# A change to a kernel

A Trainium2 kernel in raw Bass. Each change is traced through the code before it is run; then its result is given, and at the end why.

## The inputs

From the reference program:

~~~python
D_MODEL = 1024
BATCH = 1
SEQ = 256
DEPTH = 1
HEAD_DIM = 64
DIL_GROUPS = ((128, 1), (512, 4), (2048, 16))
A_HEADS_PER_GROUP = 4
A_HEADS = A_HEADS_PER_GROUP * len(DIL_GROUPS)
A_OUT = A_HEADS_PER_GROUP * HEAD_DIM
B_HEADS = 4
B_V_DIM = 2 * HEAD_DIM
B_OUT = B_HEADS * B_V_DIM
C_HEADS = 4
C_OUT = C_HEADS * HEAD_DIM
IDX_HEADS = 8
IDX_DIM = 64
TOPK_MAX = 256
D_FF = 2816
NUM_BUCKETS = 32
MAX_DISTANCE = 2048
BIAS_HEADS = A_HEADS + B_HEADS + C_HEADS
Q_BLOCK = 128
RMS_EPS = 1e-6
A_QKV_COLS = 3 * A_HEADS * HEAD_DIM
B_QK_COLS = 4 * B_HEADS * HEAD_DIM
B_V_COLS = B_HEADS * B_V_DIM
C_COLS = C_HEADS * HEAD_DIM + 2 * HEAD_DIM
IDX_COLS = IDX_HEADS * IDX_DIM + IDX_DIM + IDX_HEADS
GATE_COLS = 3 * D_MODEL
N_IN = A_QKV_COLS + B_QK_COLS + B_V_COLS + C_COLS + IDX_COLS + GATE_COLS
CTX_LEN = 256
GRID_W = 64
HY_WIDTH = 512
HY_BANDS = 16
HY_EMB = 2 * HY_BANDS + 1
HY_FILTER_ORDER = 64
HY_DECAY_TARGET = 1e-2
HY_DECAY_SHORT = 0.3
HY_DECAY_LONG = 1.5
def setup_inputs(seed=0):
    out = dict(first_inputs(seed))
    for name, value in second_inputs(seed + 1).items():
        if name != "x":
            out[name + "_2"] = value
    return out
def setup_inputs(seed=0):
    import zlib
    import numpy as np
    out = dict(_drawn_inputs(seed))
    spreads = {}
    factors = {'diff_lambda': 3.464,
     'hy_conv_b_2': 3.187,
     'hy_ffn_b1_2': 4.201,
     'hy_ffn_b2_2': 2.736,
     'hy_freq_2': 7.518,
     'rw_ln_b_2': 7.163}
    for name, (base, spread) in spreads.items():
        noise = np.random.default_rng([zlib.crc32(name.encode()), seed]).standard_normal(out[name].shape)
        drawn = base * np.exp(spread * noise) if base else spread * noise
        out[name] = jnp.asarray(drawn.astype(out[name].dtype))
    for name, factor in factors.items():
        out[name] = (out[name] * factor).astype(out[name].dtype)
    return out
~~~

## The kernel

This version passes the check below. Parts that the changes do not touch are left out, as marked.

~~~python
import math
from contextlib import ExitStack
import concourse.bass as bass
import numpy as np
from concourse import mybir
P = 128
T = 256
TT = T // P
D = 1024
KC = D // P
D_FF = 2816
FC = D_FF // P
HD = 64
# ... lines 14 to 25 left out
RW_WIDTH = 512
# ... lines 27 to 41 left out
        self.src, self.first = [], {}
    def mark(self, name):
        self.first[name] = len(self.src)
# ... lines 45 to 78 left out
class Chain:
    def __init__(self, eng, sem):
        self.eng, self.sem, self.n = eng, sem, 0
    def __call__(self, ins):
        self.n += 1
        ins.then_inc(self.sem, 1)
        self.eng.wait_ge(self.sem, self.n)
    def add(self, ins):
        self.n += 1
        ins.then_inc(self.sem, 1)
    def sync(self):
        self.eng.wait_ge(self.sem, self.n)
# ... lines 91 to 141 left out
    xn, ss, ps = g.xn, g.ss, g.ps
# ... lines 143 to 181 left out
        self.nc, self.g, self.S, self.src, self.xn, self.j = nc, g, S, src, xn, j
# ... lines 183 to 201 left out
        t, half = q // 2, q % 2
# ... lines 203 to 207 left out
        t, half = q // 2, q % 2
# ... lines 209 to 227 left out
    order = [(0, 0), (1, 0), (0, 1), (1, 1)]
    def __init__(self, nc, g, S, src, gain, pair, first):
        self.nc, self.g, self.S, self.src, self.gain, self.pair, self.first = nc, g, S, src, gain, pair, first
    def quarter(self, q, k):
        t, half = self.order[q]
# ... lines 233 to 236 left out
        for q, (t, half) in enumerate(self.order):
# ... lines 238 to 244 left out
        nc, g, S = self.nc, self.g, self.S
# ... lines 246 to 258 left out
        nc, g, S = self.nc, self.g, self.S
# ... lines 260 to 271 left out
def setup_phase(nc, g, I):
    with ExitStack() as ctx:
        S = Sems(nc, ctx, "setup")
        rows = ctx.enter_context(nc.sbuf_tensor("vec_rows", [P, 2, P], F32))
        buckets = ctx.enter_context(nc.sbuf_tensor("buckets", [NUM_BUCKETS, BIAS_HEADS + DIST], F32))
        dmask = ctx.enter_context(nc.sbuf_tensor("dist_mask", [BIAS_HEADS, DIST], F32))
        wide = ctx.enter_context(nc.sbuf_tensor("wide_rows", [12, T], F32))
        dbias = g.dist_bias
        lamv = ctx.enter_context(nc.sbuf_tensor("lam_rows", [P, 4 * HD + 8], F32))
# ... lines 281 to 327 left out
            nc.tensor.transpose(g.ps[:, 1, 0:NB], rows[0:NB, 1, :], g.ident[0:NB, 0:NB]).then_inc(S["cols"], 1)
# ... lines 329 to 352 left out
        S = Sems(nc, ctx, name)
# ... lines 354 to 359 left out
        xt, ps = g.xt2, g.ps
        first = g.stream.first[name]
# ... lines 362 to 494 left out
class Gates:
    def __init__(self, nc, g, S, pr, parts, i0, n):
        self.nc, self.g, self.S, self.pr, self.parts, self.i0, self.n = nc, g, S, pr, parts, i0, n
# ... lines 498 to 528 left out
    def copy_out(self, act, m):
# ... lines 530 to 533 left out
        for t in range(TT):
            ins = self.nc.scalar.activation(self.pr[:, t, c0:c0 + n], self.g.ps[:, 7, 256 * t:256 * t + n], ACT.Copy,
                                            scale=self.g.ss[:, 6 + t:7 + t])
        ins.then_inc(self.S["gate_copied"], 1)
QK_HEADS_A, QK_HEADS_B, QK_HEADS_C = 24, 16, 5
QT_CHUNKS = ([(A_COL + P * i, "qk_gain", 0 if i < 6 else 1) for i in range(12)]
# ... lines 540 to 543 left out
def mixer_phase(nc, g):
    with ExitStack() as ctx:
        S = Sems(nc, ctx, "mix")
        def sb(name, shape):
            return ctx.enter_context(nc.sbuf_tensor(name, shape, F32))
        pr = sb("proj", [P, TT, N_IN])
        ps = g.ps
# ... lines 551 to 553 left out
        with ExitStack() as inner:
# ... lines 555 to 574 left out
            def _(act):
                entry.act(act)
                act.wait_ge(S1["rstd"], 1)
                def copy(k):
                    wait_used(g, act, in0 + k)
                    dst, src = copy_out(k)
                    for t in range(TT):
                        ins = nc.scalar.activation(dst[:, t], src[:, t], ACT.Copy, scale=g.ss[:, 6 + t:7 + t])
                    ins.then_inc(S1["copied"], 1)
# ... lines 584 to 591 left out
def mixer_attention(nc, g, pr, gate0, n_gates):
    with ExitStack() as ctx:
        S = Sems(nc, ctx, "att")
        def sb(name, shape):
            return ctx.enter_context(nc.sbuf_tensor(name, shape, F32))
        ps = g.ps
        qt = sb("qt", [P, len(QT_CHUNKS), T])
        hs = sb("head_sums", [P, TT, 48])
        parts = [ctx.enter_context(nc.sbuf_tensor(f"gate_{part}", [P, 2, WT // 4], F32R)) for part in ("whi", "wlo")]
        gates = Gates(nc, g, S, pr, parts, gate0, n_gates)
        with ExitStack() as inner:
# ... lines 603 to 618 left out
            order = plain + [i for i in range(len(QT_CHUNKS)) if i not in plain]
# ... lines 620 to 686 left out
                    nc.vector.tensor_copy(bias_pairs[:, n], ps[:, 4 + n % 3, :]).then_inc(S1["flipped"], 1)
# ... lines 688 to 736 left out
        S = Sems(nc, ctx, "idx")
        def sb(name, shape):
            return ctx.enter_context(nc.sbuf_tensor(name, shape, F32))
        relu = sb("relu", [P, 2, 2, T])
        wix = sb("wix", [P, TT, IDX_HEADS])
        ps = g.ps
# ... lines 743 to 800 left out
        ch(nc.vector.match_replace(out=wk, in_to_replace=top[:], in_values=src, imm_value=-3e38))
# ... lines 802 to 816 left out
def softmax_units(nc, g, pr, qt, score, keep, gates):
    with ExitStack() as ctx:
        S = Sems(nc, ctx, "sm")
        def sb(name, shape):
            return ctx.enter_context(nc.sbuf_tensor(name, shape, F32))
# ... lines 822 to 825 left out
        ps, o = g.ps, g.o
# ... lines 827 to 860 left out
        def _(pe):
# ... lines 862 to 886 left out
            def outputs(i):
# ... lines 888 to 891 left out
                for j in range(n_turn[u]):
                    for kt in range(t + 1):
# ... lines 894 to 898 left out
                        first = n == 0 if joint else kt == 0
# ... lines 900 to 1034 left out
def column_product(nc, g, pe, i, bank, entry=None):
# ... lines 1036 to 1051 left out
def turn_rows(nc, g, pe, S, src, dst_name, n, bank0=0):
    q = 0
    for t in range(TT):
        for half in range(n // 4):
# ... lines 1056 to 1062 left out
def turned_place(g, dst, q, n, bank0=0):
    t, half = q // (n // 4), q % (n // 4)
    return (dst[:, 4 * half:4 * half + 4, P * t:P * t + P],
            g.ps[:, bank0 + q % 2, :].rearrange("p (k n) -> p k n", k=4))
def turned_hi(nc, g, act, S, pair, dst_name, n, bank0=0):
# ... lines 1068 to 1070 left out
def turned_lo(nc, g, dve, S, pair, dst_name, n, bank0=0):
# ... lines 1072 to 1078 left out
        S = Sems(nc, ctx, "mo")
        def sb(name, shape):
            return ctx.enter_context(nc.sbuf_tensor(name, shape, F32))
        ps, o = g.ps, g.o
# ... lines 1083 to 1261 left out
def token_product(nc, g, pe, lhs, i0, n_tiles, k0=0):
# ... lines 1263 to 1279 left out
    def sb(name, shape):
        return ctx.enter_context(nc.sbuf_tensor(name, shape, F32))
    g.ps = ctx.enter_context(nc.psum_tensor("ps", [P, 8, 512], F32))
# ... lines 1283 to 1288 left out
    g.scale, g.shift = sb("scale", [P, 3, KC]), sb("shift", [P, 3, KC])
# ... lines 1290 to 1311 left out
        def sb(name, shape):
            return mine.enter_context(nc.sbuf_tensor(name, shape, F32))
# ... lines 1314 to 1344 left out
CH = 32
NCH = T // CH
PAIRS = 4
# ... lines 1348 to 1369 left out
class Modulation:
# ... lines 1371 to 1373 left out
        def sb(nm, shape, scope=ctx):
            return scope.enter_context(nc.sbuf_tensor(f"{name}_{nm}", shape, F32))
        self.nc, self.g, self.I, self.S, self.ps = nc, g, I, S, g.ps
# ... lines 1377 to 1382 left out
        self.csil, self.rows = sb("csil", [P, KC, 32]), sb("mod_rows", [P, 2, 256])
# ... lines 1384 to 1398 left out
        I, S = self.I, self.S
# ... lines 1400 to 1420 left out
        S = self.S
# ... lines 1422 to 1437 left out
        S = self.S
# ... lines 1439 to 1441 left out
    def pe(self, pe, k):
        S, ps, mm_, fz = self.S, self.ps, self.nc.tensor.matmul, self.fz
# ... lines 1444 to 1545 left out
        S, nc, g = self.S, self.nc, self.g
# ... lines 1547 to 1550 left out
        S, nc = self.S, self.nc
# ... lines 1552 to 1570 left out
    def pool(self, pool):
        S, tt = self.S, self.nc.gpsimd.tensor_tensor
        ch = Chain(pool, S["pool"])
# ... lines 1574 to 1581 left out
        S, g, ps, v, arg, k2 = self.S, self.g, self.ps, self.nc.vector, self.arg, self.k2
# ... lines 1583 to 1616 left out
        S, g, v = self.S, self.g, self.nc.vector
# ... lines 1618 to 1637 left out
def feature_product(g, nc, pe, S, i0, n_chunks, x, banks=4, after={}):
# ... lines 1639 to 1658 left out
def mix_neighbours(v, ch, dst, src, own, prev, nxt, add=None):
# ... lines 1660 to 1669 left out
class UnitKeys:
    def __init__(self, nc, g, I, S, sb, keys, banks, squares=None):
        self.nc, self.g, self.I, self.S, self.keys, self.banks = nc, g, I, S, keys, banks
        self.squares, self.norm = squares or sb("key_squares", [P, PAIRS, T]), sb("key_norm", [RW_HEADS, 2, T])
        self.sum, self.back = sb("head_sum", [P, PAIRS * RW_HEADS]), sb("head_back", [RW_HEADS, RW_WIDTH])
    def load(self, sp):
        sp.dma_start(self.sum[:], self.I["k_headsum"]).then_inc(self.S["key_consts"], 16)
# ... lines 1677 to 1713 left out
def context_phase(nc, g, I, z):
    with ExitStack() as ctx:
        S = Sems(nc, ctx, "ctx")
        def sb(name, shape):
            return ctx.enter_context(nc.sbuf_tensor(name, shape, F32))
        raw, table = sb("ctx_raw", [P, 9, T]), sb("ctx_table", [P, 1])
# ... lines 1720 to 1740 left out
        def _(act):
# ... lines 1742 to 1744 left out
            def copy_out(k):
                for n in range(2 * k, min(2 * k + 2, 9)):
                    wait_feature(g, act, S, i0, n, 8)
                    nc.scalar.copy(raw[:, n, :], g.ps[:, n % 4, 0:T]).then_inc(S["fcopied"], 1)
# ... lines 1749 to 1786 left out
def project_phase(nc, g, I, z, zh, yh):
    with ExitStack() as ctx:
        S = Sems(nc, ctx, "proj2")
        def sb(name, shape):
            return ctx.enter_context(nc.sbuf_tensor("pj_" + name, shape, F32))
        raw = sb("raw", [P, 4, T])
# ... lines 1793 to 1796 left out
        ps, hs = g.ps, g.hs
# ... lines 1798 to 1811 left out
        def _(pe):
            mm_ = nc.tensor.matmul
# ... lines 1814 to 1853 left out
        def _(act):
            def copy_out(k):
                for n in (2 * k, 2 * k + 1):
# ... lines 1857 to 1859 left out
                    nc.scalar.copy(raw[:, n % 4, :], ps[:, n % banks, 0:T]).then_inc(S["fcopied"], 1)
                if k == 5:
                    act.wait_ge(S["zturn"], 1)
                    for t in range(TT):
                        nc.scalar.copy(zt[:, t], ps[:, 4 + t, :]).then_inc(S["zt"], 1)
# ... lines 1865 to 1874 left out
        def _(dve):
# ... lines 1876 to 1888 left out
            def multiply(h):
                cols = slice(T * h, T * h + T)
# ... lines 1891 to 1897 left out
                v.tensor_tensor(ys[:, 2:4, cols], ys[:, 2:4, cols], cross[:, 2:4], ALU.add).then_inc(S["ys"], 1)
# ... lines 1899 to 1925 left out
def recurrence_phase(nc, g, I, z, store, ctx_only, name):
    with ExitStack() as ctx:
        def sb(n, shape):
            return ctx.enter_context(nc.sbuf_tensor(f"{name}_{n}", shape, F32))
        ar, bk = sb("ar", [P, PAIRS, 2, T]), sb("bk", [P, PAIRS, 2, T])
        tok = sb("tok", [P, 3, TT, RW_WIDTH])
        pc = sb("pc", [P, PAIRS, NCH])
        part = {"tm": sb("tm", [P, NCH, PAIRS, HD]), "rm": sb("rm", [P, NCH, PAIRS, HD])}
        if not ctx_only:
            part |= {"g1": sb("g1", [P, PAIRS, T]), "g2": sb("g2", [P, TT, RW_HEADS, P])}
# ... lines 1936 to 1940 left out
def recurrence_inputs(nc, g, I, z, ar, bk, tok, pc, store, part, st, ctx_only, name, d):
    with ExitStack() as ctx:
        S = Sems(nc, ctx, name + "i")
        def sb(nm, shape):
            return ctx.enter_context(nc.sbuf_tensor(f"{name}i_{nm}", shape, F32))
# ... lines 1946 to 1949 left out
        ps, kk = g.ps, g.kk
        turn0 = 2 if d else 6
        before = States(nc, g, S, store, part, st, ctx_only, 0) if d else None
# ... lines 1953 to 1960 left out
        first, last = (CH - 1, 0) if d else (0, CH - 1)
# ... lines 1962 to 1992 left out
        def _(act):
# ... lines 1994 to 2003 left out
            nc.scalar.activation(grown[:], cum[:], ACT.Exp, scale=DECAY).then_inc(S["exp"], 1)
            nc.scalar.activation(shrunk[:], cum[:], ACT.Exp, scale=-DECAY).then_inc(S["exp"], 1)
            nc.scalar.activation(pc[:], chunked(cum[:])[:, :, :, last], ACT.Exp, scale=DECAY).then_inc(S["exp"], 1)
            q = 0
            for j in range(d, 4):
                for t in range(TT):
                    act.wait_ge(S["tokturn"], q + 1)
                    dst = store["v"][:, t, :] if j == 0 else tok[:, j - 1, t, :]
                    nc.scalar.copy(dst, ps[:, turn0 + q % 2, :]).then_inc(S["tokcopy"], 1)
# ... lines 2013 to 2032 left out
        def _(dve):
# ... lines 2034 to 2057 left out
            ch.add(v.tensor_copy(chunked(ar[:, :, 0, :])[:, :, :, first], chunked(kk[:])[:, :, :, first]))
            v.tensor_tensor(chunked(ar[:, :, 0, :])[:, :, :, later], chunked(kk[:])[:, :, :, later],
                            chunked(grown[:])[:, :, :, sooner], ALU.mult).then_inc(S["ready"], 1)
            move_state()
            dve.wait_ge(S["exp"], 2)
            ch.sync()
            v.tensor_tensor(bk[:, :, 0, :], rated[:], shrunk[:], ALU.mult).then_inc(S["bk"], 1)
            move_state()
            dve.wait_ge(S["keys"], 1)
            ch(v.tensor_tensor(bk[:, :, 1, :], keys[:], shrunk[:], ALU.mult))
            move_state()
            dve.wait_ge(S["exp"], 3)
            dve.wait_ge(S["ready"], 2)
            v.tensor_tensor(chunked(ebk[:, 1]), chunked(bk[:, :, 1, :]), pc[:].unsqueeze(3).to_broadcast([P, PAIRS, NCH, CH]),
                            ALU.mult).then_inc(S["ready"], 1)
            if not ctx_only:
                ch(v.tensor_tensor(ar[:, :, 1, :], r, grown[:], ALU.mult))
            if d and not ctx_only:
# ... lines 2076 to 2082 stand in the diff
            return ctx.enter_context(nc.sbuf_tensor(f"{name}c_{nm}", shape, F32))
        S = Sems(nc, ctx, name + "c")
        ps, v = g.ps, nc.vector
# ... lines 2086 to 2130 stand in the diff
            def by_chunks(out, hs, left, right):
# ... lines 2132 to 2146 stand in the diff
                                for e in range(2):
# ... lines 2148 to 2154 stand in the diff
                                        mm = mm_(out[:, 64:96], bb[:, 0], a[:, 0], start=True, stop=True)
                                    elif kind == 1:
                                        mm = mm_(out[:, 64:128], bb[:, 0], a[:, 0:2], start=True, stop=True)
# ... lines 2158 to 2352 stand in the diff
        self.nc, self.g, self.S, self.store, self.part, self.st, self.ctx_only, self.d = nc, g, S, store, part, st, ctx_only, d
        self.moves = NCH if ctx_only else NCH - 1
    def chunk(self, n):
        return NCH - 1 - n if self.d else n
    def pe_step(self, pe, n):
        nc, S, st, ps, part = self.nc, self.S, self.st, self.g.ps, self.part
        k = self.chunk(n)
        pe.wait_ge(S["state"], n + 1)
        if n < self.moves:
            for pr in range(PAIRS):
                for par in range(2):
                    lo = HD * par
                    o0 = 256 * (n % 2) + pr * HD
                    mm = nc.tensor.matmul(ps[lo:lo + HD, 6, o0:o0 + HD], part["tm"][lo:lo + HD, k, pr],
                                          st[lo:lo + HD, n, pr], start=True, stop=True)
            mm.then_inc(S["moved"], 1)
        if self.ctx_only:
# ... lines 2370 to 2372 left out
        for par in range(2):
            h = 2 * pr_of + par
            nc.tensor.matmul(ps[:, par, 256 * of_t + HD * pr_of:256 * of_t + HD * pr_of + HD], part["g2"][:, of_t, 4 * (pr_of // 2) + 2 * par + pr_of % 2],
                             self.store["v"][:, of_t, HD * h:HD * h + HD], start=n == 0, stop=False, skip_group_check=True)
        for pr in range(PAIRS):
            for par in range(2):
                lo = HD * par
                mm = nc.tensor.matmul(ps[CH * c:CH * c + CH, par, 256 * t + HD * pr:256 * t + HD * pr + HD],
                                      part["g1"][lo:lo + HD, pr, CH * k:CH * k + CH], st[lo:lo + HD, n, pr],
# ... lines 2382 to 2389 left out
    def dve_step(self, dve, n):
        dve.wait_ge(self.S["moved"], n + 1)
        dst = self.store["carry"][:, self.d] if n == NCH - 1 else self.st[:, n + 1]
        o0 = 256 * (n % 2)
        self.nc.vector.tensor_tensor(dst, self.g.ps[:, 6, o0:o0 + 256].rearrange("p (c e) -> p c e", e=HD),
                                     self.part["rm"][:, self.chunk(n)], ALU.add).then_inc(self.S["state"], 1)
# ... lines 2396 to 2407 left out
        S = Sems(nc, ctx, name + "s")
# ... lines 2409 to 2433 left out
def merge_phase(nc, g, I, z, yh, store):
    with ExitStack() as ctx:
        S = Sems(nc, ctx, "mg")
        def sb(name, shape):
            return ctx.enter_context(nc.sbuf_tensor("mg_" + name, shape, F32))
# ... lines 2439 to 2448 left out
        ps, v = g.ps, nc.vector
# ... lines 2450 to 2476 left out
        def _(pe):
            mm_ = nc.tensor.matmul
# ... lines 2479 to 2528 left out
        def _(act):
# ... lines 2530 to 2542 left out
            nc.scalar.copy(g.xt2[0][:, 0:4], yh[:]).then_inc(S["yh_hi"], 1)
# ... lines 2544 to 2546 left out
            for t in range(TT):
                nc.scalar.copy(*branch_rows(0, t)).then_inc(S["yt_hi"], 1)
            split_hi(nc, g, act, out0 + 1)
            def hi(q):
                act.wait_ge(S["mt_turned"], q + 1)
                nc.scalar.copy(*turned_mixed(0, q)).then_inc(S["mt_hi"], 1)
# ... lines 2553 to 2657 left out
def router_phase(nc, g, I, xet, mt, aff):
    with ExitStack() as ctx:
        S = Sems(nc, ctx, "rt")
        def sb(name, shape):
            return ctx.enter_context(nc.sbuf_tensor("rt_" + name, shape, F32))
# ... lines 2663 to 2669 left out
        ps, v = g.ps, nc.vector
        gain, shift = g.scale[:, 2, :], g.shift[:, 2, :]
        zero = g.xquarter[:].rearrange("p a n -> p (a n)")
# ... lines 2673 to 2681 left out
        def _(pe):
# ... lines 2683 to 2702 left out
            pe.wait_ge(S["slots"], 1)
# ... lines 2704 to 2717 left out
        def _(act):
            act.wait_ge(S["turned"], 1)
            for k in range(4, 8):
                ins = nc.scalar.activation(xt[:, k], ps[:, k // 2, T * (k % 2):T * (k % 2) + T], ACT.Identity,
                                           scale=gain[:, k:k + 1], bias=shift[:, k:k + 1])
# ... lines 2723 to 2728 left out
            for t in range(TT):
                nc.scalar.copy(xn_hi[:, t], g.xn[:, t]).then_inc(S["xn_hi"], 1)
        @block.gpsimd
        def _(pool):
            nc.gpsimd.memset(zero, 0.0).then_inc(S["zeroed"], 1)
# ... lines 2734 to 2738 left out
        def _(dve):
# ... lines 2740 to 2753 left out
            v.tensor_tensor(aff[:], aff[:], st[:, :, 3:4].to_broadcast([P, TT, NE]), ALU.mult).then_inc(S["aff"], 1)
# ... lines 2755 to 2758 left out
            v.tensor_tensor(sel[:, 0], sel[:, 0], sel[:, 2], ALU.mult).then_inc(S["slots"], 1)
# ... lines 2760 to 2762 left out
            for t in range(TT):
                v.tensor_tensor(pick[:, t], mt[:, t].unsqueeze(2).to_broadcast([P, NE, CAP]),
                                iota[:].unsqueeze(1).to_broadcast([P, NE, CAP]), ALU.is_equal).then_inc(S["pick"], 1)
# ... lines 2766 to 2769 left out
def expert_phase(nc, g, I, xet, mt, aff, out_dram):
    with ExitStack() as ctx:
        S = Sems(nc, ctx, "ex")
        def sb(name, shape):
            return ctx.enter_context(nc.sbuf_tensor("ex_" + name, shape, F32))
# ... lines 2775 to 2781 left out
        ps, v = g.ps, nc.vector
# ... lines 2783 to 2788 left out
        def _(sp):
            for n in range(EX_LATE, NE * TPE, 2):
# ... lines 2791 to 2793 left out
                if n == ER:
                    sp.dma_start(post[:], g.post_dram[0:1, 1].to_broadcast([P, D])).then_inc(S["post"], 16)
# ... lines 2796 to 2800 left out
        def _(pe):
            mm_ = nc.tensor.matmul
            def expert(e):
# ... lines 2804 to 2819 left out
                for c in range(4):
                    cols = hid[:].rearrange("s (p h) -> s h p", h=4)[:, c, :]
# ... lines 2822 to 2861 left out
        def _(dve):
# ... lines 2863 to 2883 left out
            for t in range(TT):
# ... lines 2885 to 2888 left out
                bank = ps[:, 2 * t:2 * t + 2, :].rearrange("p b n -> p (b n)")
                ch(v.scalar_tensor_tensor(tmp[:, t], bank, ss[:, 4 + t:5 + t], post[:], ALU.mult, ALU.mult))
                v.tensor_tensor(g.x[:, t], g.x[:, t], tmp[:, t], ALU.add).then_inc(S["done"], 1)
def second_block(nc, g, I, out_dram, dump=None):
    with ExitStack() as ctx:
        def sb(name, shape):
            return ctx.enter_context(nc.sbuf_tensor(name, shape, F32))
# ... lines 2896 to 2936 left out
def constants_2():
# ... lines 2938 to 2942 left out
    blk16 = i // 16 == j // 16
    masks = []
# ... lines 2945 to 2949 left out
    blkmask = p[:, None] // CH == p[None, :] // CH
# ... lines 2951 to 3011 left out
~~~

## The check

Each version is built for the chip and then run in the instruction-level simulator with its race detector on. The run must end, and the outputs must be finite and agree with the reference within bounds. A version can fail by a data race, a semaphore race, a deadlock, NaN or inf, wrong values, a read of memory that it has not written, or a refusal by the build. The simulator fills memory that was never written with NaN and refuses most reads of bytes that still belong to an earlier tile. The race detector takes semaphore waits and drains, with what follows from them, as order. Queue order serves between TensorE's matmuls and transposes, except in the row-tile case below; on another engine it does not order a compute instruction's write after an earlier compute instruction's read, whatever the distance. It also counts as data races, when nothing orders them, two engines on one PSUM bank and 32-partition quadrant, reads included; two matmuls from different row tiles of one tiling mode into one bank and quadrant; and two Pool instructions in which different Q7 cores both read or both write the same 16 partitions, the cores being counted from each operand's start partition. A wait on an engine's compute instruction covers its earlier compute instructions. Most reads of SBUF or PSUM bytes last written under another tensor's name are refused, padding included.

## Change 1, to the kernel above

~~~diff
--- before.py
+++ after.py
@@ -2076,7 +2076,8 @@
                 before.dve_outputs(dve)
             if not ctx_only:
                 dve.wait_ge(S["keys_kept"], 1)
-CHUNK_ROUNDS = 10
+CHUNK_ROUNDS = 13
+BEHIND = 6
 def recurrence_chunks(nc, g, ar, bk, tok, pc, store, part, ctx_only, name, d):
     with ExitStack() as ctx:
         def sb(nm, shape):
@@ -2086,45 +2087,59 @@
         tm, rm, vtok = part["tm"], part["rm"], store["v"]
         n_raw = 96 if ctx_only else 160
         wide = HD if ctx_only else HD + CH
-        raw = sb("raw", [P, 2, 4, 5 * CH])
-        off = sb("off", [P, 2, 4, CH])
-        spread = sb("spread", [P, 2, 2, 4, P])
-        factor = sb("factor", [P, 2, 4, CH])
-        flipped = sb("flipped", [P, 2, 3, 4, CH])
-        addend, two = sb("addend", [P, 2, 2, 4, CH]), sb("two", [P, 2, 2, 4, CH])
-        yt3 = sb("yt3", [P, 2, 4, CH])
-        f1, coupled, ftil = (sb(nm, [P, 2, 4, wide]) for nm in ("f1", "coupled", "ftil"))
-        km = coupled[:, :, :, 0:HD]
-        g2c = None if ctx_only else sb("g2c", [P, 2, 4, CH])
+        its = [(t, h4) for t in range(TT) for h4 in range(2)]
+        NQ = len(its)
+        raw = sb("raw", [P, NQ, 4, 5 * CH])
+        off = sb("off", [P, NQ, 4, CH])
+        both = sb("both", [P, NQ, 8 * P])
+        front = sb("front", [P, NQ, 12 * CH])
+        pair = sb("pair", [P, NQ, 2, 4, CH])
         eye = g.pat[:, 0:CH]
-        its = [(t, h4) for t in range(TT) for h4 in range(2)]
-        by_dve = [3, 2, 2, 2, 1, 0, 0, 1, 1 if ctx_only else 2, 1 if ctx_only else 2]
+        RAW, SPREAD, FLIPPED, TWO, LOW3, FTIL, KM = 1, 2, 4, 6, 7, 8, 9
+        G2 = KM if ctx_only else KM + 1
+        KEPT, HIGH, YT3, FACTOR, F1, COUPLED, RM = 2, 3, 6, 7, 8, 9, 10
         block = ctx.enter_context(nc.Block(no_gpsimd_drain=True))
+        def by_heads(x):
+            return x.rearrange("p (h n) -> p h n", h=4)
+        def spread(q):
+            return both[:, q].rearrange("p (k h n) -> p k h n", k=2, h=4)
+        def factor(q):
+            return by_heads(both[:, q, 0:P])
+        def coupled(q):
+            return by_heads(both[:, q, P:P + 4 * wide])
+        def ftil(q):
+            return by_heads(both[:, q, 4 * P:4 * P + 4 * wide])
+        def flipped(q):
+            return front[:, q].rearrange("p (k c j) -> p k c j", k=3, c=4)
+        def f1(q):
+            return by_heads(front[:, q, 0:4 * wide])
+        def yt3(q):
+            return pair[:, q, 0]
+        def g2c(q):
+            return pair[:, q, 1]
         def order():
-            for it in range(0, len(its), 2):
-                for r in range(CHUNK_ROUNDS):
-                    for j in range(2):
-                        yield its[it + j], r, it + j
+            for step in range(CHUNK_ROUNDS + BEHIND):
+                for q in range(len(its)):
+                    r = step - BEHIND * (q // 2)
+                    if 0 <= r < CHUNK_ROUNDS:
+                        yield q, r
         def group(i):
             return slice(CH * i, CH * i + CH)
-        def evacuated(n, r):
-            return (n // 2) * sum(by_dve) + sum(by_dve[:r])
         def head_columns(h4, hs):
             h = 4 * h4 + 2 * (hs % 2) + hs // 2
             return slice(HD * h, HD * h + HD)
-        def bank(h4, r):
-            return 4 * h4 + 3 - r % 2
-        def spread_mask(x, n):
-            return x.rearrange("p (c j) -> p c j", c=4).unsqueeze(1).to_broadcast([P, n, 4, CH])
-        def spread_places(s, r):
+        def bank(q, r):
+            return ps[:, 2 * q + (r + 1) % 2, :]
+        def own(q):
+            return ps[:, 2 * q:2 * q + 2, :].rearrange("p e (k n) -> p (e k) n", k=2)
+        def by_chunk(q):
+            return ps[:, 2 * q:2 * q + 2, :].rearrange("p b (c n) -> p (b c) n", c=2)
+        def slots(q, r):
+            return by_heads(bank(q, r)[:, 0:4 * wide])
+        def spread_places(q, r):
             first, k0, n = {1: (0, 0, 8), 2: (P, 0, 8), 3: (P, 1, 4)}[r]
-            return (ps[:, bank(s, r), first:first + CH * n].rearrange("p (m j) -> p m j", j=CH),
-                    spread[:, s].rearrange("p k m (c j) -> p (k m) c j", c=4)[:, 4 * k0:4 * k0 + n])
-        def spread_low(s, r):
-            packed, places = spread_places(s, r)
-            n, rows = packed.shape[1], slice(0, HD)
-            mask = g.blkmask[rows, 0:HD].rearrange("p (c j) -> p c j", c=2).unsqueeze(1).to_broadcast([HD, n, 2, CH])
-            return v.tensor_tensor(places[rows, :, 0:2], packed[rows].unsqueeze(2).to_broadcast([HD, n, 2, CH]), mask, ALU.mult)
+            return (bank(q, r)[:, first:first + CH * n].rearrange("p (m j) -> p m j", j=CH),
+                    both[:, q].rearrange("p (m c j) -> p m c j", m=8, c=4)[:, 4 * k0:4 * k0 + n])
         @block.tensor
         def _(pe):
             mm_ = nc.tensor.matmul
@@ -2132,15 +2147,10 @@
                 for c in range(4):
                     mm = mm_(out[group(c), wide * hs:wide * hs + wide], left[group(c)], right[group(c)], start=True, stop=True)
                 return mm
-            for (t, h4), r, n in order():
-                s, out = h4, ps[:, bank(h4, r), :]
-                if r or n >= 2:
-                    pe.wait_ge(S[f"evacuated{h4}"], evacuated(n, r))
-                if 1 <= r <= 4:
-                    pe.wait_ge(S[f"spread_high{h4}"], 4 * (n // 2) + r)
+            for q, r in order():
+                (t, h4), out = its[q], bank(q, r)
+                by_dve, by_act = S[f"by_dve{q}"], S[f"by_act{q}"]
                 if r == 0:
-                    if n >= 2:
-                        pe.wait_ge(S[f"rm_copied{h4}"], n // 2)
                     for k in range(2):
                         for kind in range(2 if ctx_only else 3):
                             for c in range(4):
@@ -2148,7 +2158,7 @@
                                     half, pr = slice(HD * e, HD * e + HD), 2 * h4 + k
                                     tok_c = slice(P * t + CH * c, P * t + CH * c + CH)
                                     a, bb = ar[half, pr, :, tok_c], bk[half, pr, :, tok_c]
-                                    out = ps[group(c), 4 * h4 + e, 256 * k:256 * k + n_raw]
+                                    out = ps[group(c), 2 * q + e, 256 * k:256 * k + n_raw]
                                     if kind == 0:
                                         mm = mm_(out[:, 0:64], a[:, 0], bb[:, 0:2], start=True, stop=True)
                                     elif ctx_only:
@@ -2158,195 +2168,194 @@
                                     else:
                                         mm = mm_(out[:, 128:160], bb[:, 1], a[:, 1], start=True, stop=True)
                 elif r == 1:
-                    a16, b16 = raw[:, s, :, 0:CH], raw[:, s, :, 2 * CH:3 * CH]
+                    pe.wait_ge(by_dve, SPREAD)
+                    pe.wait_ge(by_act, KEPT)
+                    a16, b16 = raw[:, q, :, 0:CH], raw[:, q, :, 2 * CH:3 * CH]
                     for hs in range(4):
-                        mm_(out[group(hs), 0:P], b16[:, hs], spread[:, s, 0, hs], start=True, stop=True)
+                        mm_(out[group(hs), 0:P], b16[:, hs], spread(q)[:, 0, hs], start=True, stop=True)
                     for hs in range(4):
-                        mm_(out[group(hs), P:2 * P], a16[:, hs], spread[:, s, 1, hs], start=True, stop=True)
+                        mm_(out[group(hs), P:2 * P], a16[:, hs], spread(q)[:, 1, hs], start=True, stop=True)
                     for hs in range(4):
-                        mm = mm_(out[group(hs), 2 * P:3 * P], eye, spread[:, s, 1, hs], start=True, stop=True)
+                        mm = mm_(out[group(hs), 2 * P:3 * P], eye, spread(q)[:, 1, hs], start=True, stop=True)
                 elif r == 2:
-                    a2, b2, yt1 = flipped[:, s, 0], flipped[:, s, 1], flipped[:, s, 2]
+                    pe.wait_ge(by_dve, FLIPPED)
+                    pe.wait_ge(by_act, HIGH + 0)
+                    a2, b2, yt1 = flipped(q)[:, 0], flipped(q)[:, 1], flipped(q)[:, 2]
                     for c in range(4):
-                        mm_(out[group(c), 0:P], yt1[:, c], spread[:, s, 0, c], start=True, stop=True)
+                        mm_(out[group(c), 0:P], yt1[:, c], spread(q)[:, 0, c], start=True, stop=True)
                     for c in range(4):
-                        mm_(out[group(c), P:2 * P], a2[:, c], spread[:, s, 1, c], start=True, stop=False)
+                        mm_(out[group(c), P:2 * P], a2[:, c], spread(q)[:, 1, c], start=True, stop=False)
                     for c in range(4):
                         mm_(out[group(c), P:2 * P], eye, g.ident[:], start=False, stop=True)
                     for c in range(4):
-                        mm = mm_(out[group(c), 2 * P:3 * P], b2[:, c], spread[:, s, 0, c], start=True, stop=True)
+                        mm = mm_(out[group(c), 2 * P:3 * P], b2[:, c], spread(q)[:, 0, c], start=True, stop=True)
                 elif r == 3:
-                    y2, b4 = two[:, s, 0], two[:, s, 1]
+                    pe.wait_ge(by_dve, TWO)
+                    pe.wait_ge(by_act, HIGH + 1)
+                    y2, b4 = pair[:, q, 0], pair[:, q, 1]
                     for hs in range(4):
-                        mm_(out[group(hs), 0:P], y2[:, hs], spread[:, s, 0, hs], start=True, stop=True)
+                        mm_(out[group(hs), 0:P], y2[:, hs], spread(q)[:, 0, hs], start=True, stop=True)
                     for hs in range(4):
-                        mm_(out[group(hs), P:2 * P], b4[:, hs], spread[:, s, 1, hs], start=True, stop=False)
+                        mm_(out[group(hs), P:2 * P], b4[:, hs], spread(q)[:, 1, hs], start=True, stop=False)
                     for hs in range(4):
                         mm = mm_(out[group(hs), P:2 * P], eye, g.ident[:], start=False, stop=True)
                 elif r == 4:
+                    pe.wait_ge(by_dve, LOW3)
+                    pe.wait_ge(by_act, YT3)
                     for c in range(4):
-                        mm = mm_(out[group(c), 0:P], yt3[:, s, c], spread[:, s, 1, c], start=True, stop=True)
+                        mm = mm_(out[group(c), 0:P], yt3(q)[:, c], spread(q)[:, 1, c], start=True, stop=True)
                 elif r == 5:
+                    pe.wait_ge(by_act, FACTOR)
                     if not ctx_only:
-                        pe.wait_ge(S[f"joined{h4}"], n // 2 + 1)
+                        pe.wait_ge(S["joined"], q + 1)
                     for hs in range(4):
-                        right = tok[:, 1, t, head_columns(h4, hs)] if ctx_only else f1[:, s, hs]
-                        mm = by_chunks(out, hs, factor[:, s, hs], right)
+                        right = tok[:, 1, t, head_columns(h4, hs)] if ctx_only else f1(q)[:, hs]
+                        mm = by_chunks(out, hs, factor(q)[:, hs], right)
                 elif r == 6:
-                    pe.wait_ge(S[f"f1_copied{h4}"], n // 2 + 1)
+                    pe.wait_ge(by_act, F1)
                     for hs in range(4):
-                        mm = by_chunks(out, hs, off[:, s, hs], f1[:, s, hs])
+                        mm = by_chunks(out, hs, off[:, q, hs], f1(q)[:, hs])
                 elif r == 7:
-                    pe.wait_ge(S[f"coupled{h4}"], n // 2 + 1)
+                    pe.wait_ge(by_act, COUPLED)
                     for hs in range(4):
-                        mm = by_chunks(out, hs, factor[:, s, hs], coupled[:, s, hs])
+                        mm = by_chunks(out, hs, factor(q)[:, hs], coupled(q)[:, hs])
                 elif r == 8:
+                    pe.wait_ge(by_dve, FTIL)
                     for hs in range(4):
-                        mm = by_chunks(out, hs, raw[:, s, hs, CH:2 * CH], ftil[:, s, hs])
+                        mm = by_chunks(out, hs, raw[:, q, hs, CH:2 * CH], ftil(q)[:, hs])
                 else:
+                    if r == 9:
+                        pe.wait_ge(by_dve, G2)
+                    elif r == 11:
+                        pe.wait_ge(by_act, RM)
+                    else:
+                        pe.wait_ge(S[f"pe{q}"], r)
                     for k in range(2):
-                        for moved in (True, False):
-                            for c in range(4):
-                                for e in range(2):
-                                    hs, rows, half = 2 * e + k, group(c), slice(HD * e, HD * e + HD)
-                                    cols, out = head_columns(h4, hs), ps[half, 4 * h4 + c, :]
-                                    if moved:
-                                        mm = mm_(out[:, 96 * k:96 * k + wide], tok[rows, 0, t, cols], ftil[rows, s, hs], start=True, stop=True)
-                                    else:
-                                        mm = mm_(out[:, 192 + HD * k:192 + HD * k + HD], km[rows, s, hs], vtok[rows, t, cols],
-                                                 start=True, stop=True)
-                mm.then_inc(S[f"pe{h4}"], 1)
+                        for c in ((0, 2), (1, 3))[(r + 1) % 2]:
+                            for e in range(2):
+                                hs, rows, out = 2 * e + k, group(c), by_chunk(q)[HD * e:HD * e + HD, c]
+                                cols = head_columns(h4, hs)
+                                if r < 11:
+                                    mm = mm_(out[:, HD * k:HD * k + HD], coupled(q)[rows, hs, 0:HD], vtok[rows, t, cols], start=True, stop=True)
+                                else:
+                                    mm = mm_(out[:, 96 * k:96 * k + wide], tok[rows, 0, t, cols], ftil(q)[rows, hs], start=True, stop=True)
+                mm.then_inc(S[f"pe{q}"], 1)
             if not ctx_only:
-                pe.wait_ge(S["g2_spread"], len(its))
-        def slots(h4, r):
-            return ps[:, bank(h4, r), 0:4 * wide].rearrange("p (h n) -> p h n", h=4)
+                pe.wait_ge(S["g2_spread"], NQ)
         @block.scalar
         def _(act):
-            for (t, h4), r, n in order():
-                if r in (4, 7, 8):
+            nc.scalar.activation(pair[:, :, 1], eye.unsqueeze(1).unsqueeze(1).to_broadcast([P, NQ, 4, CH]), ACT.Copy, scale=-1.0
+                                 ).then_inc(S["minus"], 1)
+            over, edge = (slice(0, 16), 0) if d else (slice(16, CH), CH - 1)
+            for q, r in order():
+                (t, h4), done = its[q], S[f"by_act{q}"]
+                if r in (7, 8, 9, 11, 12):
                     continue
-                b, s = 4 * h4, h4
+                act.wait_ge(S[f"pe{q}"], r + 1)
                 if r == 0:
-                    act.wait_ge(S["zeros"], 1)
-                    act.wait_ge(S[f"evacuated{h4}"], evacuated(n, 0) + 1)
+                    act.wait_ge(S["zeros"], q + 1)
+                    act.wait_ge(S[f"by_dve{q}"], RAW)
                     for c in range(4):
-                        ins = nc.scalar.copy(spread[group(c), s, 1, :, group(c)], raw[group(c), s, :, 2 * CH:3 * CH])
-                    ins.then_inc(S[f"spread_high{h4}"], 1)
-                    continue
-                if r < 4:
-                    packed, places = spread_places(s, r)
-                    act.wait_ge(S[f"pe{h4}"], CHUNK_ROUNDS * (n // 2) + r + 1)
+                        ins = nc.scalar.copy(spread(q)[group(c), 1, :, group(c)], raw[group(c), q, :, 2 * CH:3 * CH])
+                    ins.then_inc(done, 1)
+                    act.wait_ge(S[f"by_dve{q}"], SPREAD)
+                    ins = nc.scalar.activation(off[:, q, :, over], own(q)[:, :, over], ACT.Copy,
+                                               scale=g.masks[:, d, 160 + edge:161 + edge])
+                elif r <= 3:
+                    packed, places = spread_places(q, r)
                     for c in (2, 3):
                         ins = nc.scalar.copy(places[group(c), :, c], packed[group(c)])
-                    ins.then_inc(S[f"spread_high{h4}"], 1)
-                    continue
-                if r == 5:
-                    act.wait_ge(S[f"pe{h4}"], CHUNK_ROUNDS * (n // 2) + 6)
-                    nc.scalar.copy(f1[:, s], slots(h4, r)).then_inc(S[f"f1_copied{h4}"], 1)
+                    if r == 3:
+                        ins.then_inc(done, 1)
+                        act.wait_ge(S[f"by_dve{q}"], LOW3)
+                        ins = nc.scalar.copy(yt3(q).rearrange("p c j -> p (c j)"), bank(q, r)[:, 0:P])
+                elif r == 4:
+                    ins = nc.scalar.copy(both[:, q, 0:P], bank(q, r)[:, 0:P])
+                elif r == 5:
+                    ins = nc.scalar.copy(front[:, q, 0:4 * wide], bank(q, r)[:, 0:4 * wide])
                 elif r == 6:
-                    act.wait_ge(S[f"pe{h4}"], CHUNK_ROUNDS * (n // 2) + 7)
-                    nc.scalar.copy(coupled[:, s], slots(h4, r)).then_inc(S[f"coupled{h4}"], 1)
+                    ins = nc.scalar.copy(both[:, q, P:P + 4 * wide], bank(q, r)[:, 0:4 * wide])
                 else:
-                    act.wait_ge(S[f"evacuated{h4}"], evacuated(n + 2, 0))
-                    nc.scalar.copy(rm[:, 4 * t:4 * t + 4, 2 * h4:2 * h4 + 2],
-                                   ps[:, b:b + 4, 192:320].rearrange("p c (k e) -> p c k e", k=2)).then_inc(S[f"rm_copied{h4}"], 1)
-            act.wait_ge(S["rm_copied0"], 2)
-            act.wait_ge(S["rm_copied1"], 2)
+                    ins = nc.scalar.copy(rm[:, 4 * t:4 * t + 4, 2 * h4:2 * h4 + 2],
+                                         by_chunk(q)[:, :, 0:P].rearrange("p c (k e) -> p c k e", k=2))
+                ins.then_inc(done, 1)
         @block.gpsimd
         def _(pool):
-            tt, copy = nc.gpsimd.tensor_tensor, nc.gpsimd.tensor_copy
-            def expand(n):
-                t, s = its[n]
-                pool.wait_ge(S[f"evacuated{s}"], evacuated(n, 1))
-                tt(addend[:, s, 0], raw[:, s, :, 0:CH], eye.unsqueeze(1).to_broadcast([P, 4, CH]), ALU.add
-                   ).then_inc(S[f"expanded{s}"], 1)
-                if not ctx_only:
-                    if n >= 2:
-                        pool.wait_ge(S[f"evacuated{s}"], evacuated(n - 2, 8))
-                    kt = tok[:, 1, t, 256 * s:256 * s + 256].rearrange("p (k e n) -> p e k n", k=2, e=2)
-                    copy(f1[:, s, :, 0:HD].rearrange("p (e k) n -> p e k n", e=2), kt)
-                    copy(f1[:, s, :, HD:wide], raw[:, s, :, 96:128]).then_inc(S[f"joined{s}"], 1)
-            def expand_g2(n):
-                t, h4 = its[n]
-                pool.wait_ge(S[f"evacuated{h4}"], evacuated(n, 9))
-                for hs in range(4):
-                    ins = tt(part["g2"][:, t, 4 * h4 + hs].rearrange("p (c j) -> p c j", c=4), g2c[:, h4, hs].unsqueeze(1).to_broadcast([P, 4, CH]),
-                             g.blkmask[:].rearrange("p (c j) -> p c j", c=4), ALU.mult)
-                ins.then_inc(S["g2_spread"], 1)
-            nc.gpsimd.memset(spread[:, :, 1], 0.0).then_inc(S["zeros"], 1)
-            expand(0)
-            expand(1)
+            tt, copy, zero = nc.gpsimd.tensor_tensor, nc.gpsimd.tensor_copy, nc.gpsimd.memset
+            for q in range(NQ):
+                zero(off[:, q], 0.0)
+                zero(both[:, q, 4 * P:8 * P], 0.0).then_inc(S["zeros"], 1)
+            for q in range(NQ):
+                pool.wait_ge(S[f"by_dve{q}"], RAW)
+                tt(pair[:, q, 0], raw[:, q, :, 0:CH], eye.unsqueeze(1).to_broadcast([P, 4, CH]), ALU.add
+                   ).then_inc(S["expanded"], 1)
+            if not ctx_only:
+                for q, (t, h4) in enumerate(its):
+                    pool.wait_ge(S[f"pe{q}"], 3)
+                    kt = tok[:, 1, t, 256 * h4:256 * h4 + 256].rearrange("p (k e n) -> p e k n", k=2, e=2)
+                    copy(f1(q)[:, :, 0:HD].rearrange("p (e k) n -> p e k n", e=2), kt)
+                    copy(f1(q)[:, :, HD:wide], raw[:, q, :, 96:128]).then_inc(S["joined"], 1)
             for pr in range(PAIRS):
                 tt(tm[:, :, pr], g.ident2[:].unsqueeze(1).to_broadcast([P, NCH, HD]),
                    pc[:, pr].unsqueeze(2).to_broadcast([P, NCH, HD]), ALU.mult).then_inc(S["diagonal"], 1)
             if not ctx_only:
-                expand_g2(0)
-                expand_g2(1)
-            expand(2)
-            expand(3)
-            if not ctx_only:
-                expand_g2(2)
-                expand_g2(3)
+                for q, (t, h4) in enumerate(its):
+                    pool.wait_ge(S[f"by_dve{q}"], G2)
+                    tt(part["g2"][:, t, 4 * h4:4 * h4 + 4].rearrange("p h (c j) -> p h c j", c=4),
+                       g2c(q).unsqueeze(2).to_broadcast([P, 4, 4, CH]),
+                       g.blkmask[:].rearrange("p (c j) -> p c j", c=4).unsqueeze(1).to_broadcast([P, 4, 4, CH]),
+                       ALU.mult).then_inc(S["g2_spread"], 1)
         @block.vector
         def _(dve):
-            ch = Chain(dve, S["dve"])
-            for s in range(2):
-                ch(v.tensor_scalar(addend[:, s, 1], eye.unsqueeze(1).to_broadcast([P, 4, CH]), -1.0, None, ALU.mult))
-            for (t, h4), r, n in order():
-                b, s = 4 * h4, h4
-                if not by_dve[r]:
+            def spread_low(q, r):
+                packed, places = spread_places(q, r)
+                n, rows = packed.shape[1], slice(0, HD)
+                mask = g.blkmask[rows, 0:HD].rearrange("p (c j) -> p c j", c=2).unsqueeze(1).to_broadcast([HD, n, 2, CH])
+                return v.tensor_tensor(places[rows, :, 0:2], packed[rows].unsqueeze(2).to_broadcast([HD, n, 2, CH]), mask, ALU.mult)
+            for q, r in order():
+                (t, h4), done = its[q], S[f"by_dve{q}"]
+                if r in (4, 5, 6, 9, 10, 11):
                     continue
-                dve.wait_ge(S[f"pe{h4}"], CHUNK_ROUNDS * (n // 2) + r + 1)
-                done = S[f"evacuated{h4}"]
-                flat = ps[:, bank(h4, r), :]
+                dve.wait_ge(S[f"pe{q}"], r + 1)
                 if r == 0:
-                    own = ps[:, b:b + 2, :].rearrange("p e (k n) -> p (e k) n", k=2)
-                    v.tensor_tensor(raw[:, s, :, 0:n_raw], own[:, :, 0:n_raw], g.masks[:, d, 0:n_raw].unsqueeze(1).to_broadcast([P, 4, n_raw]),
+                    v.tensor_tensor(raw[:, q, :, 0:n_raw], own(q)[:, :, 0:n_raw], g.masks[:, d, 0:n_raw].unsqueeze(1).to_broadcast([P, 4, n_raw]),
                                     ALU.mult).then_inc(done, 1)
-                    v.tensor_tensor(spread[:, s, 0].rearrange("p h (c j) -> p h c j", c=4),
-                                    own[:, :, 0:CH].unsqueeze(2).to_broadcast([P, 4, 4, CH]),
-                                    spread_mask(g.blk16[:, d], 4), ALU.mult).then_inc(done, 1)
-                    ins = v.tensor_tensor(off[:, s], own[:, :, 0:CH], g.masks[:, d, 160:192].unsqueeze(1).to_broadcast([P, 4, CH]), ALU.mult)
+                    ins = v.tensor_tensor(spread(q)[:, 0].rearrange("p h (c j) -> p h c j", c=4),
+                                          own(q)[:, :, 0:CH].unsqueeze(2).to_broadcast([P, 4, 4, CH]),
+                                          g.blk16[:, d].rearrange("p (c j) -> p c j", c=4).unsqueeze(1).to_broadcast([P, 4, 4, CH]), ALU.mult)
                 elif r == 1:
-                    spread_low(s, r).then_inc(done, 1)
-                    dve.wait_ge(S[f"spread_high{h4}"], 4 * (n // 2) + 2)
-                    ins = v.tensor_tensor(flipped[:, s], flat[:, 0:3 * P].rearrange("p (k c j) -> p k c j", k=3, c=4),
+                    spread_low(q, r).then_inc(done, 1)
+                    dve.wait_ge(S[f"by_act{q}"], HIGH)
+                    ins = v.tensor_tensor(flipped(q), bank(q, r)[:, 0:3 * P].rearrange("p (k c j) -> p k c j", k=3, c=4),
                                           g.pat[:, 64:160].rearrange("p (k j) -> p k j", k=3).unsqueeze(2).to_broadcast([P, 3, 4, CH]), ALU.add)
                 elif r == 2:
-                    dve.wait_ge(S[f"expanded{h4}"], n // 2 + 1)
-                    spread_low(s, r).then_inc(done, 1)
-                    dve.wait_ge(S[f"spread_high{h4}"], 4 * (n // 2) + 3)
-                    ins = v.tensor_tensor(two[:, s].rearrange("p k h j -> p (k h j)"), flat[:, 0:2 * P],
-                                          addend[:, s].rearrange("p k h j -> p (k h j)"), ALU.add)
+                    spread_low(q, r).then_inc(done, 1)
+                    dve.wait_ge(S[f"by_act{q}"], HIGH + 1)
+                    dve.wait_ge(S["expanded"], q + 1)
+                    dve.wait_ge(S["minus"], 1)
+                    flat = pair[:, q].rearrange("p k h j -> p (k h j)")
+                    ins = v.tensor_tensor(flat, bank(q, r)[:, 0:2 * P], flat, ALU.add)
                 elif r == 3:
-                    spread_low(s, r).then_inc(done, 1)
-                    dve.wait_ge(S[f"spread_high{h4}"], 4 * (n // 2) + 4)
-                    ins = v.tensor_copy(yt3[:, s].rearrange("p c j -> p (c j)"), flat[:, 0:P])
-                elif r == 4:
-                    ins = v.tensor_copy(factor[:, s].rearrange("p h j -> p (h j)"), flat[:, 0:P])
+                    ins = spread_low(q, r)
                 elif r == 7:
-                    ins = v.tensor_tensor(ftil[:, s], slots(h4, r), f1[:, s], ALU.add)
+                    ins = v.tensor_tensor(ftil(q), slots(q, r), f1(q), ALU.add)
                 elif r == 8:
                     kt = tok[:, 2, t, 256 * h4:256 * h4 + 256].rearrange("p (k e n) -> p e k n", k=2, e=2)
-                    ins = v.tensor_tensor(km[:, s].rearrange("p (e k) n -> p e k n", e=2),
-                                          slots(h4, r)[:, :, 0:HD].rearrange("p (e k) n -> p e k n", e=2), kt, ALU.add)
+                    ins = v.tensor_tensor(coupled(q)[:, :, 0:HD].rearrange("p (e k) n -> p e k n", e=2),
+                                          slots(q, r)[:, :, 0:HD].rearrange("p (e k) n -> p e k n", e=2), kt, ALU.add)
                     if not ctx_only:
                         ins.then_inc(done, 1)
-                        if n >= 2:
-                            dve.wait_ge(S["g2_spread"], n - 1)
-                        ins = v.tensor_tensor(g2c[:, s], slots(h4, r)[:, :, HD:wide], raw[:, s, :, 128:160], ALU.add)
+                        ins = v.tensor_tensor(g2c(q), slots(q, r)[:, :, HD:wide], raw[:, q, :, 128:160], ALU.add)
                 else:
-                    if n < 2:
-                        dve.wait_ge(S["diagonal"], PAIRS)
+                    dve.wait_ge(S["diagonal"], PAIRS)
                     part_tm = tm[:, 4 * t:4 * t + 4, 2 * h4:2 * h4 + 2]
-                    out = ps[:, b:b + 4, 0:192].rearrange("p c (k n) -> p c k n", k=2)
+                    out = by_chunk(q)[:, :, 0:192].rearrange("p c (k n) -> p c k n", k=2)
                     ins = v.tensor_tensor(part_tm, out[:, :, :, 0:HD], part_tm, ALU.add)
                     if not ctx_only:
-                        ins.then_inc(done, 1)
-                        own = slice(P * t, P * t + P)
-                        ins = v.tensor_tensor(part["g1"][:, 2 * h4:2 * h4 + 2, own].rearrange("p k (c j) -> p k c j", c=4),
-                                              ps[:, b:b + 4, 0:192].rearrange("p c (k n) -> p k c n", k=2)[:, :, :, HD:wide],
-                                              ar[:, 2 * h4:2 * h4 + 2, 1, own].rearrange("p k (c j) -> p k c j", c=4), ALU.add)
+                        own_t = slice(P * t, P * t + P)
+                        ins = v.tensor_tensor(part["g1"][:, 2 * h4:2 * h4 + 2, own_t].rearrange("p k (c j) -> p k c j", c=4),
+                                              out.rearrange("p c k n -> p k c n")[:, :, :, HD:wide],
+                                              ar[:, 2 * h4:2 * h4 + 2, 1, own_t].rearrange("p k (c j) -> p k c j", c=4), ALU.add)
                 ins.then_inc(done, 1)
 class States:
     def __init__(self, nc, g, S, store, part, st, ctx_only, d):
~~~

### Trace

1. Hunks in order.
- Constants: `CHUNK_ROUNDS` 10→13, new `BEHIND = 6`.
- Buffers: per-`s` tiles become per-`q` tiles (`NQ` = 4): `raw`, `off`, `both`, `front`, `pair`. `spread`/`factor`/`coupled`/`ftil` alias `both`, `flipped`/`f1` alias `front`, and `yt3`/`g2c` alias `pair`.
- `order()`: now staggered. Banks become 2q and 2q+1.
- PE: waits on `by_dve{q}` and `by_act{q}`; the last products are split into rounds 9 to 12.
- ACT: writes -eye, `spread`, `off`, `yt3`, `factor`, `f1`, `coupled`, `rm`.
- Pool: zeroes, then an `expanded` loop, a `joined` loop, the diagonal, then `g2`.
- DVE: `raw`, `spread`, `flipped`, `pair`, `ftil`, `km`, `g2c`, `tm`, `g1`.

2. Space. New bytes per partition: `raw` 10240, `off` 2048, `both` 16384, `front` 6144, `pair` 4096, total 38912. Old, with `wide` = 96: 5120+1024+8192+1024+3072+2048+2048+1024+9216+1024 = 33792. Growth is 5120 B. The other tiles' shapes are partly left out, so no total can be formed.

3. Do the DVE counts match the constants? r0 gives 1, 2 (`RAW`, `SPREAD`); r1 gives 3, 4 (`FLIPPED` = 4); r2 gives 5, 6 (`TWO`); r3 gives 7 (`LOW3`); r7 gives 8 (`FTIL`); r8 gives 9, and 10 without `ctx_only` (`G2` = `KM + 1`); with `ctx_only`, `G2` = 9. They match.

4. ACT counts: r0 gives 1, 2 (`KEPT`); r1 gives 3 (`HIGH`); r2 gives 4; r3 gives 5, 6 (`YT3`); r4 gives 7; r5 gives 8; r6 gives 9; r10 gives 10 (`RM`). They match.

5. Bank sharing in rounds 0 to 3. In r0, e selects the row tile and also the bank 2q+e, so two row tiles never share a bank. DVE reads `own(q)` twice; ACT reads it for `off` only after `act.wait_ge(S[f"by_dve{q}"], SPREAD)`. In r1 to r3, DVE's `spread_low` reads rows 0–63 and ACT reads rows 64–127, which are different quadrants. The Trainium skill (PSUM) says different quadrants of one bank run clean. DVE's full read in r1 follows `HIGH`, and ACT's full read in r3 follows `LOW3`. Closed.

6. Aliases. `factor` overwrites `both[0:128]` after pe ≥ 5, and the last reader of spread 0 is PE r3. `coupled` (128:512) is written after pe ≥ 7. `ftil` (512:896) is written after pe ≥ 8, and PE r4 was the last reader of spread 1. `f1` overlays `flipped`, and Pool's write waits for `S[f"pe{q}"]` ≥ 3, the end of r2. `yt3` is written after pe ≥ 4, when PE r3 has read `pair`. `km` is written after pe ≥ 9, past r7's read of `coupled`. No unordered pair appears.

7. Rounds 9 to 12. `by_chunk` places c = 0, 1 in bank 2q and c = 2, 3 in bank 2q+1. r9 runs c = 0, 2 and r10 runs c = 1, 3 after `pe.wait_ge(S[f"pe{q}"], r)` with r = 10, which r9's increment supplies. r11 follows `RM`, and ACT's copy for it waited for pe ≥ 11. r12 waits for pe ≥ 12. So row tiles sharing a bank are separated by semaphore waits.

8. `off` is zeroed by Pool before each `zeros` increment, and ACT waits for q+1. ACT then writes only the `over` columns, scaled by one mask column. Whether that column equals the old mask depends on the definition of `g.masks`, which is left out. The operand is a [P, 1] SBUF scale, which is legal.

9. Engine progress under `order()`. Step s yields r = s − 6·(q//2). For s = 0 to 5 only q = 0, 1 run, with r = s. At s = 6 come (0,6), (1,6), (2,0), (3,0). All of PE, ACT and DVE walk this order.

10. First trips: PE runs (0,0), (1,0). DVE writes `raw` for q = 0 and 1, so `by_dve0` and `by_dve1` reach `RAW`. Pool's `expanded` loop passes its first two trips and `expanded` = 2. DVE at (0,2) needs `expanded` ≥ 1 and at (1,2) needs 2: both met. `minus` is set at the start of ACT. Rounds 3 and 4 of q = 0, 1 need only DVE and ACT, and so proceed.

11. Can Pool fill `f1` in time for r5? Without `ctx_only`, PE at step 5, (0,5), issues `pe.wait_ge(S["joined"], q + 1)`, so it needs `joined` ≥ 1. Pool's stream is first the complete loop `for q in range(NQ): pool.wait_ge(S[f"by_dve{q}"], RAW)`, and only then the loop that increments `joined`. The third trip, q = 2, waits for `by_dve2` ≥ 1.

12. Who raises `by_dve2`? Only DVE at (2,0), after `dve.wait_ge(S[f"pe{q}"], r + 1)`, that is `pe2` ≥ 1. That increment comes from PE's (2,0) at step 6, which stands in PE's stream after (0,5) at step 5. PE holds at (0,5) for `joined`; Pool holds at q = 2 for `by_dve2`; DVE needs `pe2`. The cycle PE → Pool → DVE → PE is closed on every schedule.

13. Does anything else increment `joined`? The only increment is on the `copy(f1(q)[:, :, HD:wide], ...)` line in the second Pool loop. Old code ran `expand(n)`, doing both jobs for one n, with items 0 and 1 first. The split into two full loops, combined with `BEHIND` = 6, loses that.

14. With `ctx_only`, PE skips the `joined` wait, so (0,5) needs only `FACTOR`, and step 6 is reached. That variant gets through. The branches under `not ctx_only` (`g1`, `g2`, States outputs) show the other variant is used, although its call site is left out.

15. Pool's remaining work: the diagonal follows the `joined` loop, and DVE waits for it only at r12. The `g2` write has three free dimensions, all operands in SBUF. Nothing there is met before the stall.

16. Weighing: counts, aliases and bank use close. The mask column and total space cannot be seen. The stall at PE (0,5) is certain in the full recurrence. The forecast is a deadlock, with PE waiting for `joined` ≥ 1 and Pool for `by_dve2` ≥ 1.

Verdict before the run: it deadlocks (chance of passing: 3 in 100).

### Result

The version deadlocked.

~~~text
DeadlockException: Deadlock detected!
simulate(): machine quiescent with 68 timeline(s) still parked — deadlock:
  core 0 I-12996: parked on SemWait { wait: SyncWait { sync_type: semaphore, id: 243, ant_name: Some("rl0c_joined"), wait_mode: sem_ge_imm, wait_value: Some(1), wait_reg: None }, receive_overhead_ns: 29 }
  core 0 I-13663: parked on SemWait { wait: SyncWait { sync_type: semaphore, id: 239, ant_name: Some("rl0c_pe0"), wait_mode: sem_ge_imm, wait_value: Some(6), wait_reg: None }, receive_overhead_ns: 8 }
[cut]
~~~

## Trying a fix

Steps 11 and 12 found this: `rl0c_joined` ≥ 1 is PE's wait at (0, 5), and `rl0c_pe0` ≥ 6 is ACT's behind it. The cut text hides Pool's wait. Pool must raise `joined` for q = 0, 1 before waiting for `by_dve2`.

~~~diff
--- before.py
+++ after.py
@@ -2286,14 +2286,16 @@
                 zero(off[:, q], 0.0)
                 zero(both[:, q, 4 * P:8 * P], 0.0).then_inc(S["zeros"], 1)
-            for q in range(NQ):
-                pool.wait_ge(S[f"by_dve{q}"], RAW)
-                tt(pair[:, q, 0], raw[:, q, :, 0:CH], eye.unsqueeze(1).to_broadcast([P, 4, CH]), ALU.add
-                   ).then_inc(S["expanded"], 1)
-            if not ctx_only:
-                for q, (t, h4) in enumerate(its):
-                    pool.wait_ge(S[f"pe{q}"], 3)
-                    kt = tok[:, 1, t, 256 * h4:256 * h4 + 256].rearrange("p (k e n) -> p e k n", k=2, e=2)
-                    copy(f1(q)[:, :, 0:HD].rearrange("p (e k) n -> p e k n", e=2), kt)
-                    copy(f1(q)[:, :, HD:wide], raw[:, q, :, 96:128]).then_inc(S["joined"], 1)
+            for q0 in range(0, NQ, 2):
+                for q in (q0, q0 + 1):
+                    pool.wait_ge(S[f"by_dve{q}"], RAW)
+                    tt(pair[:, q, 0], raw[:, q, :, 0:CH], eye.unsqueeze(1).to_broadcast([P, 4, CH]), ALU.add
+                       ).then_inc(S["expanded"], 1)
+                if not ctx_only:
+                    for q in (q0, q0 + 1):
+                        t, h4 = its[q]
+                        pool.wait_ge(S[f"pe{q}"], 3)
+                        kt = tok[:, 1, t, 256 * h4:256 * h4 + 256].rearrange("p (k e n) -> p e k n", k=2, e=2)
+                        copy(f1(q)[:, :, 0:HD].rearrange("p (e k) n -> p e k n", e=2), kt)
+                        copy(f1(q)[:, :, HD:wide], raw[:, q, :, 96:128]).then_inc(S["joined"], 1)
             for pr in range(PAIRS):
                 tt(tm[:, :, pr], g.ident2[:].unsqueeze(1).to_broadcast([P, NCH, HD]),
~~~

Pool now needs only `pe0` and `pe1` at 3, reached at step 2, to raise `joined` to 2 before step 5. The second pair needs `RAW` from step 6 and `pe` at 3 from step 8, ahead of (2, 5) at step 11; the diagonal then precedes r12 at step 12. Counts keep their q order and no tile grows. The main risk is a second fault behind the stall, such as the mask column used for `off`, whose definition is left out. Chance of passing: 85 in 100.

The patched version gave wrong values.

~~~text
output 0 (1, 256, 1024): relative error 7.855e-02 (under 2e-2 is asked for); farthest at (0, 85, 585): 1.210587501525879 for -1.3363765478134155
~~~

### A second try, on top of the first

The deadlock is gone; a fault it hid now shows: output 0 is off by 7.855e-02 where under 2e-2 is asked for. `off` holds products of `ar` token i (partition) with `bk` token j (column). For d = 0, `first` is 0, and `later` tokens of `ar` take `grown` at `sooner`, so likely j precedes i: the coupling between 16-token halves has i ≥ 16, j < 16. Change 1's `over` line instead picks columns 16 to 31 and mask column 191, likely zero there, so `off` stays zero and r6 adds no coupling. With `d` set, the order reverses and needs columns 16 to 31, but gets 0 to 15. The two arms are swapped; a repair must exchange them, column and slice together, keeping ACT's copy. The definition of `g.masks` is left out.

~~~diff
--- before.py
+++ after.py
@@ -2247,5 +2247,5 @@
             nc.scalar.activation(pair[:, :, 1], eye.unsqueeze(1).unsqueeze(1).to_broadcast([P, NQ, 4, CH]), ACT.Copy, scale=-1.0
                                  ).then_inc(S["minus"], 1)
-            over, edge = (slice(0, 16), 0) if d else (slice(16, CH), CH - 1)
+            over, edge = (slice(16, CH), CH - 1) if d else (slice(0, 16), 0)
             for q, r in order():
                 (t, h4), done = its[q], S[f"by_act{q}"]
~~~

For d = 0 the copy fills columns 0 to 15, scaled by column 160, and for d = 1 columns 16 to 31, scaled by column 191; each should be constant over its half, as in the old full mask. Pool still zeroes the other half, and waits, counts and space are unchanged. The risk is that the left-out masks are laid out otherwise, or that a further value fault exists. The direction of both scans speaks for the exchange. Chance of passing: 90 in 100.

The patched version passed the check.

The passing run confirms both repairs together: with the Pool reorder alone, values failed. The exchange of the `over` arms was not run alone. The patch cures both faults and gives up only Pool's doing `expanded` for q = 2, 3 ahead of `joined` for q = 0, 1; the stagger and the half-width copy stay. The second cause guessed, and said so, at the left-out `g.masks`. The patched version was not run on a chip.

## Why change 1 failed

Two rules decide the case, both from the code. Each engine's stream is in order, so a wait placed ahead of an increment delays it; where such waits form a cycle, they deadlock on every schedule. Before the change, Pool's `expand(n)` did both jobs for one item, and the old `order()` ran all rounds of items 0 and 1 before items 2 and 3. A chip would hang as well, since no increment can arrive; the Trainium skill on debugging hangs names unsatisfiable semaphore waits as a cause.

The second rule: a product that scales half of a block by one mask column equals the full masked product only if that half holds every nonzero of the mask, the column serves for all of it, and the other half of the destination holds zeros, which Pool's `zero(off[:, q], 0.0)` provides. The old DVE line multiplied all 32 columns by `g.masks[:, d, 160:192]`, so the mask itself chose the half for each `d`. Change 1 moved that choice into `over` and `edge`, with the arms exchanged. The mask's contents are left out, but the wrong values and the pass after the exchange bear this out.

The trace in hindsight. The forecast was right, and by the true cause for the deadlock. Steps 11 to 13 decided it: `joined` needed by (0,5), Pool held at q = 2, `pe2` raised only at step 6. Recounted: 38912 and 33792 bytes, growth 5120; `G2` = 10 with `wide` = 96; `RM` = 10. Step 8 left the mask column open on the unprinted `g.masks` and did not question the choice of columns in `over`. A second, value fault stood there: with the deadlock gone the run gave wrong values, and the patched version, which reverses both choices by `d`, passed. The printed `ar` lines, with `first`, already hinted at which half each direction needs. Step 2 could form no total; the failing version did build and reach the simulator, which settles space. Step 14 leaned on an unprinted call site; the wait on `rl0c_joined`, which PE issues only without `ctx_only`, confirms that the full variant ran.

To carry over. When one helper engine's per-item jobs are split into separate full loops while the consumer's order becomes staggered, check that no job needed by an early item stands behind a wait on a later item that the consumer has yet to issue. When a full mask is replaced by a slice and one column, check for each direction that the slice is where the mask is nonzero.
